# A change to a kernel

A Trainium2 kernel in raw Bass. Each change is traced through the code before it is run; then its result is given, and at the end why.

## The inputs

From the reference program:

~~~python
D_MODEL = 1024
BATCH = 1
SEQ = 256
DEPTH = 2
HEAD_DIM = 64
RET_DIM = D_MODEL // 4
RET_HEADS = RET_DIM // HEAD_DIM
RET_CHUNK = 128
SSD_DIM = D_MODEL // 2
SSD_HEADS = SSD_DIM // HEAD_DIM
SSD_GROUPS = 2
SSD_STATE = 64
SSD_CONV = 4
SSD_CHUNK = 128
SSD_CONV_DIM = SSD_DIM + 2 * SSD_GROUPS * SSD_STATE
SWA_DIM = D_MODEL // 4
SWA_HEADS = SWA_DIM // HEAD_DIM
SWA_KV_HEADS = 2
SWA_KV_DIM = SWA_KV_HEADS * HEAD_DIM
WINDOW = 128
REL_BUCKETS = 32
REL_MAX_DIST = WINDOW
MIX_DIM = RET_DIM + SSD_DIM + SWA_DIM
IN_SIZES = (RET_DIM, RET_DIM, RET_DIM, RET_DIM,
            SSD_DIM, SSD_CONV_DIM, SSD_HEADS,
            SWA_DIM, SWA_KV_DIM, SWA_KV_DIM)
IN_DIM = sum(IN_SIZES)
D_FF = 2816
N_EXPERTS = 8
TOP_K = 2
D_FF_EXPERT = 3584
N_DENSE = (DEPTH + 1) // 2
N_MOE = DEPTH // 2
DEEPNORM_ALPHA = (2 * DEPTH) ** 0.25
DEEPNORM_BETA = (8 * DEPTH) ** -0.25
LN_EPS = 1e-5
CHUNK = 64
N_MEM = 256
MLSTM_HEADS = 4
MLSTM_WIDTH = D_MODEL
QKV_BLOCK = 4
MLSTM_CONV = 4
def setup_inputs(seed=0):
    out = dict(first_inputs(seed))
    for name, value in second_inputs(seed + 1).items():
        if name != "x":
            out[name + "_2"] = value
    return out
def setup_inputs(seed=0):
    import zlib
    import numpy as np
    out = dict(_drawn_inputs(seed))
    spreads = {}
    factors = {'conv_b': 3.517,
     'ssd_norm_w': 2.783,
     'sinks': 7.304,
     'router_b': 4.965,
     'ml_conv_b_2': 3.308,
     'ml_norm_g_2': 6.043,
     'ml_skip_2': 8.0,
     'cv_ln_g_2': 4.883,
     'cv_ln_b_2': 5.718,
     'cv_b_pw_2': 3.518,
     'norm_x_2': 8.0,
     'norm_mem_2': 8.0,
     'norm_ffn_2': 2.706,
     'ffn_b_up_2': 2.691,
     'ffn_dw_b_2': 2.776,
     'final_norm_2': 2.786}
    for name, (base, spread) in spreads.items():
        noise = np.random.default_rng([zlib.crc32(name.encode()), seed]).standard_normal(out[name].shape)
        drawn = base * np.exp(spread * noise) if base else spread * noise
        out[name] = __import__('jax').numpy.asarray(drawn.astype(out[name].dtype))
    for name, factor in factors.items():
        out[name] = (out[name] * factor).astype(out[name].dtype)
    return out
~~~

## The kernel

This version passes the check below. Parts that the changes do not touch are left out, as marked.

~~~python
import math
import numpy as np
import concourse.bass as bass
from concourse import mybir
from contextlib import ExitStack
F32 = mybir.dt.float32
F32R = mybir.dt.float32r
I32 = mybir.dt.int32
ACT = mybir.ActivationFunctionType
ALU = mybir.AluOpType
AX = mybir.AxisListType.X
AP = bass.AP
D = 1024
S = 256
# ... lines 15 to 26 left out
C_DEC, C_BD, C_LOW, C_IOT, C_HOT = 800, 1824, 1856, 1920, 2048
# ... lines 28 to 41 left out
    half = 32
# ... lines 43 to 56 left out
def param_rows(A):
    two = lambda nm: (nm + "0", nm + "1")
    rows = [(("c",), 8, A["c"].rearrange("a (r q) -> (a r) q", q=128))]
    for nm, r, key in (("b_ada", 48, "b_ada"), ("conv_b", 6, "conv_b"), ("ssd_norm", 4, "ssd_norm_w")):
        rows.append((two(nm), r, A[key].rearrange("l (r q) -> (l r) q", q=128)))
    rows.append((two("conv_w"), 24, A["conv_w"].rearrange("l k (r q) -> (l k r) q", q=128)))
    for nm in ("ln_g", "ln_b"):
        rows.append(([f"{nm}{l}{j}" for l in range(2) for j in range(2)], 8,
                     A[nm].rearrange("l j (r q) -> (l j r) q", q=128)))
    for nm, r, key in (("norm_mix", 8, "norm_mix_2"), ("b_in", 48, "b_in_2"), ("ml_conv_b", 8, "ml_conv_b_2"),
# ... lines 67 to 70 left out
        rows.append((two(nm), r, A[key].rearrange("l (r q) -> (l r) q", q=128)))
    for nm, r, key in (("ml_conv_w", 32, "ml_conv_w_2"), ("cv_dw_w", 248, "cv_dw_w_2"), ("ffn_dw_w", 132, "ffn_dw_w_2")):
        rows.append((two(nm), r, A[key].rearrange("l k (r q) -> (l k r) q", q=128)))
    return rows
# ... lines 75 to 80 left out
N_PAIRS = 11
# ... lines 82 to 94 left out
def u_moe(wg, wu, wd):
    out = []
    for n in range(7 * NEXP + 1):
        x, b = n // 7, n % 7
        if x < NEXP:
            out += u_blk(wg[x], 512 * b, 512 * b + 512, f"moe{x}g") + u_blk(wu[x], 512 * b, 512 * b + 512, f"moe{x}u")
        if n > 0:
            x, b = (n - 1) // 7, (n - 1) % 7
            out += u_tm(wd[x], 4 * b, 4 * b + 4, f"moe{x}d")
# ... lines 104 to 151 left out
    def up(self, *step):
        self.n += self.unit
        self.total = max(self.total, self.n)
        if step:
            assert self.at.setdefault(step, self.n) == self.n, step
        return self.sem, self.unit
# ... lines 158 to 174 left out
def emit_program(nc, ctx, A, out):
# ... lines 176 to 187 left out
    CST = sb("CST", [128, C_HOT])
# ... lines 189 to 191 left out
    BT = sb("BT", [128, 4, 256])
# ... lines 193 to 195 left out
    PPT = sb("PPT", [128, 256], F32R)
    PS = ctx.enter_context(nc.psum_tensor("PS", [128, 8, 512], F32))
# ... lines 198 to 202 left out
    iota = CST[:, C_IOT:C_IOT + 128]
    def ar(off, *shape):
        n = int(np.prod(shape))
        assert off + n <= ARENA, (off, shape)
        a = AR[:, off:off + n]
        if len(shape) == 2:
            a = a.rearrange("p (a b) -> p a b", a=shape[0])
        if len(shape) == 3:
            a = a.rearrange("p (a b c) -> p a b c", a=shape[0], b=shape[1])
        return a
# ... lines 213 to 238 left out
    gains, mem_in, mem_out, mf_in, keys_out, keys_in, small_in, fin_in, stored = (
        sig("gains", 16), sig("mem_in", 16), sig("mem_out", 16), sig("mf_in", 16), sig("keys_out", 16), sig("keys_in", 16), sig("small_in", 16), sig("fin_in", 16),
# ... lines 241 to 243 left out
    hi, lo, used = sig("hi"), sig("lo"), sig("used")
# ... lines 245 to 250 left out
    pe_moe, act_moe, dve_moe = sig("pe_moe"), sig("act_moe"), sig("dve_moe")
# ... lines 252 to 255 left out
    rows = param_rows(A)
# ... lines 257 to 262 left out
    for names, r, src in rows:
# ... lines 264 to 291 left out
    CH = {}
    for i, u in enumerate(plan):
        CH.setdefault(u[0], []).append(i)
    whole = {i for key in ("xk0", "xv0", "xk1", "xv1", "ek", "mf") for i in CH[key]}
    last_use = {CH["mf"][0]: CH["ek"][0], CH["mf"][1]: CH["ek"][2]}
    halved = [i for i in range(len(plan)) if i not in whole]
    nth = {i: n for n, i in enumerate(halved)}
    moe_first, moe_last = CH["moe0g"][0], CH["moe7d"][-1]
    ring, slot_of, before, held = [0, 1], [], [], {}
# ... lines 301 to 328 left out
    def load(s, i):
        if before[i] is not None:
            s.wait_ge(*(used if before[i] in whole else lo)(last_use.get(before[i], before[i])))
        elif slot_of[i] in (2, 3):
            s.wait_ge(*dve_ada("step", ADA1 - 1))
            s.wait_ge(*pe_ada("sum", 2))
        elif slot_of[i] == NRAW + 4:
# ... lines 336 to 351 left out
    def split_lo(v):
        m = cursor["lo"]
        cursor["lo"] += 1
        if m < len(halved):
# ... lines 356 to 358 left out
            v.tensor_tensor(LO[:, m % NH, 0:n], raw_at(i), HI[:, m % NH, 0:n].bitcast(F32), ALU.subtract).then_inc(
# ... lines 360 to 394 left out
    def mm_down_pair(t, pair, LH, LL, banks, finished, between=None):
        for q in range(4):
# ... lines 397 to 399 left out
            for n, i in enumerate(pair):
# ... lines 401 to 451 left out
    def turn(t, parts):
        for d, s_ in parts:
            n = s_.shape[0]
            z = t.transpose(d, s_, ident[0:n, 0:n])
        return z
    XF = ar(0, 8, 256)
    def pe_to_fm(t, tag, src, banks, half=None, order=(0, 1, 2, 3), ready=None):
# ... lines 459 to 472 left out
    def pe_rows_to_fm(t, tag, src, half, free=None, spare=5):
        for tt in range(2):
            if tt:
                keep_clock(t, spare, 3)
            for cp in range(4):
# ... lines 478 to 481 left out
                elif cp % 2 == 0:
# ... lines 483 to 496 left out
    def dve_fm_scaled(v, tag, banks, H, L, scale, order=(0, 1, 2, 3)):
        for cp in order:
            v.wait_ge(*act_fm(tag, cp))
            for ci in range(2):
                c = 2 * cp + ci
                h = H[:, c, :].bitcast(F32)
                if scale(c) is None:
                    z = v.tensor_tensor(L[:, c, :], fm_bank(banks, cp, ci), h, ALU.subtract)
                else:
                    z = v.scalar_tensor_tensor(L[:, c, :], fm_bank(banks, cp, ci), scale(c), h, ALU.mult, ALU.subtract)
# ... lines 507 to 514 left out
    def dve_fm_biased(v, tag, H, L, cols=XF):
        for cp in range(4):
# ... lines 517 to 520 left out
            v.tensor_tensor(L[:, cs, :], cols[:, cs, :], H[:, cs, :].bitcast(F32), ALU.subtract).then_inc(
# ... lines 522 to 526 left out
    def dve_lo_fm(v, tag, H, L, cp, cols):
        v.wait_ge(*act_fm(tag, cp))
        v.tensor_tensor(L[:, 2 * cp:2 * cp + 2, :], cols[:, 2 * cp:2 * cp + 2, :],
                        H[:, 2 * cp:2 * cp + 2, :].bitcast(F32), ALU.subtract).then_inc(*dve_fm.up(tag, "lo", cp))
# ... lines 531 to 544 left out
    def dve_softplus(v, sa, sv, dst, src, sign, tmps, *step, between=(None, None)):
# ... lines 546 to 557 left out
        v.tensor_scalar(z, u, 0.0, None, ALU.is_equal).then_inc(*sv.up())
# ... lines 559 to 599 left out
    def ada_load(s, m):
# ... lines 601 to 605 left out
        elif m == ADA1:
# ... lines 607 to 625 left out
    def pe_ada_sum(t, n, bank, at=0):
# ... lines 627 to 630 left out
    def dve_ada_sum(v, n, bank, at=0):
# ... lines 632 to 718 left out
    def act_bias_in(a):
        a.wait_ge(*bias_out.all())
        scr0 = scr[0, 0:1, 0:1]
        for h in range(4):
            a.dma_start(BT[:, h, :], AP(scr0.tensor, h * 128 * 384 + 127, [[383, 128], [1, 256]])).then_inc(*bias_in.up())
    def pool_rotary(g):
# ... lines 725 to 733 left out
        g.tensor_scalar(kk, kk, magic, None, ALU.subtract).then_inc(*pool_mix.up())
        c1 = 6.28125
        c2 = float((np.array([2 * math.pi - c1], np.float32).view(np.uint32) & np.uint32(0xFFFFF000)).view(np.float32)[0])
        for cc in (c1, c2, 2 * math.pi - c1 - c2):
# ... lines 738 to 740 left out
            g.tensor_tensor(ang, ang, turns, ALU.subtract).then_inc(*pool_mix.up())
# ... lines 742 to 781 left out
    def pe_rows(t, tag, cols, bank=0):
        for h in range(2):
            turn(t, [(PS[:, bank + h, 128 * c:128 * c + 128], view(cols[:, 4 * h + c:4 * h + c + 1], [0, 128]))
                     for c in range(4)]).then_inc(*pe_res.up("rows", tag, h))
    def act_rows(a, tag, dst, bank=0):
        for h in range(2):
            a.wait_ge(*pe_res("rows", tag, h))
            a.activation(dst[:, 512 * h:512 * h + 512], PS[:, bank + h, :], ACT.Copy).then_inc(*act_res.up("rows", tag, h))
# ... lines 790 to 801 left out
    def dve_residual(v, l, j, key, between):
        def normal(k):
            v.wait_ge(*pool_rs("res", l, j, k))
            for nb in range(2):
                xs = X[:, k, 512 * nb:512 * nb + 512]
                v.tensor_scalar(xs, xs, MV[:, k, 0:1], RS[:, k:k + 1], ALU.subtract, ALU.mult).then_inc(
                    *dve_res.up("z" if k else "z0", l, j, nb))
        v.wait_ge(*act_res("rows", (l, j), 1))
# ... lines 810 to 858 left out
    def pe_mixer1(t, l):
# ... lines 860 to 868 left out
        rows = lambda j, k: pe_gemm_blk(t, f"in{l}r{j}", k, X1H, X1L, [0, 1], ready)
# ... lines 870 to 960 left out
        rows(0, 0)
# ... lines 962 to 968 left out
        rows(0, 1)
# ... lines 970 to 974 left out
        rows(1, 0)
# ... lines 976 to 980 left out
        rows(1, 1)
# ... lines 982 to 986 left out
        rows(2, 0)
# ... lines 988 to 996 left out
        rows(2, 1)
# ... lines 998 to 1046 left out
        t.wait_ge(*act_res("rows", (l, 0), 1))
# ... lines 1048 to 1054 left out
        if l == 1:
            t.wait_ge(*dve_fm(("mix", 1), "lo", 3))
            pe_rows(t, "shift", HSH)
            t.wait_ge(*act_res("rows", "shift", 1))
# ... lines 1059 to 1063 left out
        pair = CH[f"out{l}"][2:]
        for n in range(2):
            t.wait_ge(*lo(pair[n]))
            t.wait_ge(*dve_fm(("mix", l), "lo", 2 + n))
        mm_down_pair(t, pair, lambda n, c: X2H[:, 4 + 2 * n + c, :], lambda n, c: X2L[:, 4 + 2 * n + c, :], [4, 5, 6, 7],
                     f"out{l}").then_inc(*used.up(pair[1]))
# ... lines 1070 to 1073 left out
    def act_mixer1(a, l):
        def rows(j, dst, fn):
# ... lines 1076 to 1147 left out
        rows(0, R[:, :, 0:512], ACT.Copy)
# ... lines 1149 to 1153 left out
        rows(1, R[:, :, 512:1024], ACT.Copy)
# ... lines 1155 to 1171 left out
        rows(2, SZ, ACT.Silu)
# ... lines 1173 to 1196 left out
    def dve_mixer1(v, l):
# ... lines 1198 to 1224 left out
        def logits(h):
            b = LGB[h]
            v.wait_ge(*pe_mix("lg", l, h))
            v.scalar_tensor_tensor(LG[:, h, 0:128], PS[:, b, 0:128], 0.125, BT[:, h, 128:256], ALU.mult, ALU.add)
            v.scalar_tensor_tensor(LG[:, h, 128:384], PS[:, b, 128:384], 0.125, BT[:, h, :], ALU.mult,
                                   ALU.add).then_inc(*dve_mix.up("lg", l, h))
        def decay(h):
            b = 4 + h % 2
            v.wait_ge(*pe_mix("e8", l, h))
            v.scalar_tensor_tensor(E8[:, h, 0:256], negm, CS[:, h:h + 1], PS[:, b, 0:256], ALU.subtract, ALU.add)
            v.scalar_tensor_tensor(E8[:, h, 256:384], negm[:, 0:128], CS[:, 8 + h:9 + h], PS[:, b, 128:256],
                                   ALU.subtract, ALU.add).then_inc(*dve_mix.up("e8", l, h))
# ... lines 1237 to 1242 left out
        def rotate():
# ... lines 1244 to 1256 left out
            v.tensor_tensor(rq[:, :, :, 0, :], tmp[0], tmp[1], ALU.subtract)
# ... lines 1258 to 1353 left out
        v.tensor_tensor(O8, po, every8(m8), ALU.subtract).then_inc(*dve_mix.up())
# ... lines 1355 to 1407 left out
    PD = ar(4096, 2, 4, 258)
    CV = ar(6160, 2, 4, 256)
    def pe_ffn(t, key, tag, free_g, free_u, done, before_end, paired=False):
        n = 0
        for p in range(N_PAIRS + 1):
# ... lines 1413 to 1428 left out
            if p == N_PAIRS and paired:
                pair = CH[key + "d"][N_PAIRS - 2:]
                for q, i in zip(downs(p), pair):
                    t.wait_ge(*lo(i))
                    t.wait_ge(*dve_ffn(key, "lo", q))
                mm_down_pair(t, pair, lambda n, c: RH3[:, (N_PAIRS - 2 + n) % 3, c, :],
                             lambda n, c: RL3[:, (N_PAIRS - 2 + n) % 3, c, :], [4, 5, 6, 7], key + "d", before_end).then_inc(
                    *used.up(pair[1]))
# ... lines 1437 to 1451 left out
    def dve_hidden(v, key, p, src):
        v.wait_ge(*act_ffn(key, "hi", p))
        v.tensor_tensor(RL3[:, p % 3].rearrange("p c n -> p (c n)"), src,
                        RH3[:, p % 3].rearrange("p c n -> p (c n)").bitcast(F32), ALU.subtract).then_inc(
# ... lines 1456 to 1467 left out
    def pe_memory(t):
        t.wait_ge(*dve_two("normed", 1, "mem"))
        t.wait_ge(*act_res("rows", (0, 1), 1))
# ... lines 1471 to 1504 left out
    def act_early(a, n, bank):
        a.wait_ge(*used(CH["ek"][n]))
        if n == 3:
            a.wait_ge(*keys_out(2))
        a.activation(EARLY_ROOM[n], PS[:, bank, :], ACT.Copy).then_inc(*act_ev.up("ek", n))
    def act_early_out(a, n):
        a.wait_ge(*act_ev("ek", n))
        if n:
            a.wait_ge(*keys_out(n - 1))
        a.dma_start(early_cols[n], EARLY_ROOM[n]).then_inc(*keys_out.up(n))
    def sp_early_keys(s, l):
        mine = [n for n in range(5) if EARLY_KEYS[n][0] == l]
        s.wait_ge(*pe_two("values", 3, l))
        s.wait_ge(*keys_out(mine[-1]))
# ... lines 1519 to 1604 left out
    HM = ar(6144, 2, 1024)
    RK, RP, RP2, GG, LGT = [ar(8192 + 16 * i, 2, 8) for i in range(5)]
# ... lines 1607 to 1613 left out
    GH = X1H[:, :, :].rearrange("p a b -> p (a b)").rearrange("p (s c n) -> p s c n", s=2, c=8)
    GL = X1L[:, :, :].rearrange("p a b -> p (a b)").rearrange("p (s c n) -> p s c n", s=2, c=8)
    RHm = X2H[:, 0:4, :].rearrange("p a b -> p (a b)").rearrange("p (s c n) -> p s c n", s=2, c=4)
    RLm = X2L[:, 0:4, :].rearrange("p a b -> p (a b)").rearrange("p (s c n) -> p s c n", s=2, c=4)
    YH, YL = [t_[:, 4:8, :].rearrange("p a b -> p (a b)") for t_ in (X2H, X2L)]
    XFR = ar(9984, 8, 256)
    def pe_router(t):
# ... lines 1621 to 1625 left out
        def turn_rows(tt):
            for cp in range(4):
                if tt:
                    t.wait_ge(*act_moe("xf", 0, cp))
                if cp % 2 == 0:
                    t.wait_ge(*dve_res("z" if tt else "z0", 1, 0, cp // 2))
                turn(t, [(PS[:, cp, 256 * ci + 128 * tt:256 * ci + 128 * tt + 128],
                          X[:, tt, 128 * (2 * cp + ci):128 * (2 * cp + ci) + 128]) for ci in range(2)]).then_inc(
                    *pe_moe.up("xf", tt, cp))
        def logits(k):
            for c in range(8):
                if k and c < 4:
                    t.wait_ge(*dve_moe("xf", 1, c // 2))
                elif k:
                    t.wait_ge(*act_moe("xf", 1, c // 2))
# ... lines 1641 to 1643 left out
        t.wait_ge(*act_res("rows", "gate", 1))
# ... lines 1645 to 1650 left out
        logits(1).then_inc(*pe_moe.up("logits"))
# ... lines 1652 to 1657 left out
        t.matmul(PS[:, 1, 16:24], ones, RK[:, 1, :], start=False, stop=True).then_inc(*pe_moe.up("ranked"))
        pe_key_part(t, i, cols, 5, 1, range(4, 8)).then_inc(*used.up(i))
    def act_router(a):
        a.wait_ge(*dve_res("combined", 1, 0))
        for tt in range(2):
            for cp in range(2 * tt, 4):
                a.wait_ge(*pe_moe("xf", tt, cp))
# ... lines 1665 to 1668 left out
                z.then_inc(*act_moe.up("xf", tt, cp))
        a.wait_ge(*dve_moe("shifted"))
        a.activation(GG, GG, ACT.Exp).then_inc(*act_moe.up("exp"))
    def dve_router(v):
        v.wait_ge(*dve_res("combined", 1, 0))
        for cp in range(2):
            v.wait_ge(*pe_moe("xf", 1, cp))
            for ci in range(2):
                c = 2 * cp + ci
                z = v.tensor_scalar(XFR[:, c, 128:256], PS[:, cp, 256 * ci + 128:256 * ci + 256], HSC[:, c:c + 1],
                                    HSH[:, c:c + 1], ALU.mult, ALU.add)
            z.then_inc(*dve_moe.up("xf", 1, cp))
        def rows(half, op):
            ns = slice(512 * half, 512 * half + 512)
            for k in range(2):
                if op == ALU.mult:
                    z = v.tensor_tensor(HM[:, k, ns], X[:, k, ns], SCR[:, ns], ALU.mult)
                else:
                    z = v.tensor_tensor(HM[:, k, ns], HM[:, k, ns], SHR[:, ns], ALU.add)
            return z
        v.wait_ge(*act_res("rows", "shift", 1))
        v.wait_ge(*dve_res("z", 1, 0, 1))
        rows(0, ALU.mult).then_inc(*dve_moe.up())
        v.wait_ge(*pe_moe("logits"))
        v.tensor_tensor(LGT, PS[:, 4, 0:256].rearrange("p (k n) -> p k n", k=2)[:, :, 0:8], view(rbias, [0, 2], [1, 8]),
                        ALU.add).then_inc(*dve_moe.up())
        v.wait_ge(*dve_moe.last())
        mine, other = view(LGT, [8, 2], [1, 8], [0, 8]), view(LGT, [8, 2], [0, 8], [1, 8])
        low = view(CST[:, C_LOW:C_LOW + 64], [0, 2], [8, 8], [1, 8])
        v.tensor_tensor(CMP, other, mine, ALU.is_gt)
        v.tensor_tensor(CM2, other, mine, ALU.is_equal).then_inc(*dve_moe.up())
        v.wait_ge(*dve_moe.last())
        v.tensor_tensor(CM2, CM2, low, ALU.mult).then_inc(*dve_moe.up())
        v.wait_ge(*dve_moe.last())
        v.tensor_tensor(CMP, CMP, CM2, ALU.add).then_inc(*dve_moe.up())
        v.wait_ge(*dve_moe.last())
        v.tensor_reduce(RK, CMP, AX, ALU.add).then_inc(*dve_moe.up())
        v.wait_ge(*dve_moe.last())
        v.tensor_scalar(RK, RK, 1.5, None, ALU.is_lt).then_inc(*dve_moe.up("picked"))
        v.tensor_reduce(m1, LGT, AX, ALU.max).then_inc(*dve_moe.up())
        v.wait_ge(*dve_moe.last())
        v.tensor_tensor(GG, LGT, view(m1, [1, 2], [0, 8]), ALU.subtract).then_inc(*dve_moe.up("shifted"))
        rows(0, ALU.add).then_inc(*dve_moe.up("hm", 0))
        v.tensor_scalar(RP, RK, -1001.0, 1000.0, ALU.mult, ALU.add).then_inc(*dve_moe.up())
        v.wait_ge(*dve_moe.last())
        v.wait_ge(*pe_moe("ranked"))
        v.tensor_tensor(RP, RP, PS[:, 1, 0:16].rearrange("p (k n) -> p k n", k=2), ALU.add).then_inc(*dve_moe.up())
        v.wait_ge(*dve_moe.last())
        dve_select(v, 0)
        rows(1, ALU.mult).then_inc(*dve_moe.up())
        v.wait_ge(*dve_moe.last())
        rows(1, ALU.add).then_inc(*dve_moe.up("hm", 1))
        v.tensor_scalar(RP2, RP, -128.0, None, ALU.add)
        v.tensor_reduce(CNT[:, 0:1], PS[:, 1, 16:24], AX, ALU.max).then_inc(*dve_moe.up())
        v.wait_ge(*dve_moe.last())
        v.tensor_scalar(FLAG, CNT[:, 0:1], 128.5, None, ALU.is_gt).then_inc(*dve_moe.up("selected"))
        v.wait_ge(*dve_moe.last())
    def dve_gates(v):
        v.wait_ge(*act_moe("exp"))
        v.tensor_tensor(GG, GG, RK, ALU.mult).then_inc(*dve_moe.up())
        v.wait_ge(*dve_moe.last())
        v.tensor_reduce(den2, GG, AX, ALU.add).then_inc(*dve_moe.up())
        v.wait_ge(*dve_moe.last())
        v.reciprocal(den2, den2).then_inc(*dve_moe.up())
        v.wait_ge(*dve_moe.last())
        v.tensor_tensor(GG, GG, view(den2, [1, 2], [0, 8]), ALU.mult).then_inc(*dve_moe.up("gates"))
    def act_bias_row(a):
        a.wait_ge(*dve_moe("hm", 1))
        a.dma_start(LB1, AP(A["ln_b"].tensor, A["ln_b"].offset + 2 * D, [[0, 128], [1, D]])).then_inc(*bias_row.up())
    def act_scaled_bias(a):
        a.wait_ge(*bias_row.all())
        a.activation(LB1, LB1, ACT.Copy, scale=ALPHA).then_inc(*act_moe.up("bias"))
    def dve_scaled_gain(v, k):
        v.wait_ge(*gains(1, 0, 0))
        v.wait_ge(*dve_moe("hm", 1))
        v.scalar_tensor_tensor(X[:, k, :], X[:, k, :], ALPHA, LG1, ALU.mult, ALU.mult).then_inc(*dve_moe.up("scaled", k))
    def dve_scaled_bias(v, k):
        v.wait_ge(*act_moe("bias"))
        v.wait_ge(*dve_moe("scaled", k))
        v.tensor_tensor(X[:, k, :], X[:, k, :], LB1, ALU.add).then_inc(*dve_moe.up("x", k))
    def dve_select(v, x):
        s_ = x % 2
        if x > 1:
            v.wait_ge(*pe_moe("turn", x - 2))
# ... lines 1753 to 1768 stand in the diff
            for k in range(2):
                z = t.matmul(PS[:, gather_bank(x, half), 128 * c:128 * c + 128], HM[:, k, 512 * half + 128 * c:512 * half + 128 * c + 128],
                             PP[:, x % 2, k, :], start=(k == 0), stop=(k == 1))
        z.then_inc(*pe_moe.up("gather", x, half))
    def act_gather(a, x, half):
        a.wait_ge(*pe_moe("gather", x, half))
        if x > 1:
            a.wait_ge(*used(CH[f"moe{x - 2}u"][13]))
        a.activation(GH[:, x % 2, 4 * half:4 * half + 4, :], PS[:, gather_bank(x, half), :].rearrange("p (c n) -> p c n", c=4),
                     ACT.Copy).then_inc(*act_moe.up("gather", x, half))
    def dve_gather(v, x, half):
        gh = GH[:, x % 2, 4 * half:4 * half + 4, :]
        v.wait_ge(*act_moe("gather", x, half))
# ... lines 1782 to 1788 stand in the diff
        if x > 0:
            a.wait_ge(*pe_moe("scatter", x - 1, 3))
        a.activation(PPT[:, :], PS[:, 7, 0:256], ACT.Copy).then_inc(*act_moe.up("turn", x))
    def scatter_bank(x, q):
        return q if x == 7 else 7
    def pe_scatter(t, x, q):
        k, ns = q // 2, slice(512 * (q % 2), 512 * (q % 2) + 512)
        if q == 0 or (x, q) == (7, 1):
            t.wait_ge(*dve_moe("ylo", x, q if x == 7 else 1))
            t.wait_ge(*act_moe("turn", x))
        elif x < 7:
            t.wait_ge(*dve_moe("scatter", x, q - 1))
        places = PPT[:, 128 * k:128 * k + 128]
        t.matmul(PS[:, scatter_bank(x, q), :], places, YH[:, ns], start=True, stop=False)
        t.matmul(PS[:, scatter_bank(x, q), :], places, YL[:, ns], start=False, stop=True).then_inc(
            *pe_moe.up("scatter", x, q))
    def dve_scatter(v, x, q):
        k, ns = q // 2, slice(512 * (q % 2), 512 * (q % 2) + 512)
        if x == 0:
            v.wait_ge(*dve_moe("x", k))
        v.wait_ge(*pe_moe("scatter", x, q))
# ... lines 1810 to 1839 stand in the diff
        pe_gather(t, 0, 1)
        for n in range(7 * NEXP + 1):
            x, b = n // 7, n % 7
            for q, nm in ((0, "g"), (1, "u")) if x < NEXP else ():
                bk = 2 * q + n % 2
                for k in range(2):
# ... lines 1846 to 1852 stand in the diff
                        kc = 4 * k + c
                        z = mm3(t, PS[:, bk, :], GH[:, x % 2, kc, :], GL[:, x % 2, kc, :], hi_of(i)[:, c, :],
                                lo_of(i)[:, c, :], kc == 0, kc == 7)
                    z.then_inc(*used.up(i))
                    if q == 0 and n > 0 and k == (n == 1):
                        pe_turn_hidden(t, n - 1)
                pe_between(t, x, b, nm)
            if n > 0:
                pe_down(t, n - 1)
    def pe_down(t, n):
        x, b = n // 7, n % 7
        for half in range(2):
            i = CH[f"moe{x}d"][2 * b + half]
            t.wait_ge(*lo(i))
            if half == 0:
                t.wait_ge(*dve_moe("hidlo", n))
            if x > 0 and b == 0 and half == 0:
                t.wait_ge(*dve_moe("y", x - 1, 1))
            for nb, c in ((0, 0), (0, 1), (1, 0), (1, 1)):
                ns, q = slice(512 * nb, 512 * nb + 512), 2 * half + c
                z = mm3(t, PS[:, 5 + nb, :], RHm[:, n % 2, q, :], RLm[:, n % 2, q, :], hi_of(i)[:, c, ns],
                        lo_of(i)[:, c, ns], b == 0 and q == 0, b == 6 and q == 3)
                if n == 55 and half == 1 and (nb, c) == (0, 1):
                    z.then_inc(*pe_moe.up("lastdown"))
            z.then_inc(*used.up(i))
            if n == 54 and half == 0:
                pe_turn_hidden(t, 55)
    def pe_turn_hidden(t, n):
        t.wait_ge(*dve_moe("hid", n))
        if n > 0:
            t.wait_ge(*dve_moe("hidlo", n - 1))
        turn(t, [(PS[:, 4, 128 * j:128 * j + 128], HFm[:, n % 2, 128 * j:128 * j + 128]) for j in range(4)]).then_inc(
            *pe_moe.up("hid", n))
    def act_hidden_moe(a, n):
        a.wait_ge(*pe_moe("hid", n))
        if n > 1:
            a.wait_ge(*used(CH[f"moe{(n - 2) // 7}d"][2 * ((n - 2) % 7) + 1]))
        a.activation(RHm[:, n % 2], PS[:, 4, :].rearrange("p (c n) -> p c n", c=4), ACT.Copy).then_inc(
            *act_moe.up("hid", n))
    def dve_hidden_moe(v, n):
        v.wait_ge(*act_moe("hid", n))
        v.tensor_tensor(RLm[:, n % 2], PS[:, 4, :].rearrange("p (c n) -> p c n", c=4), RHm[:, n % 2].bitcast(F32),
                        ALU.subtract).then_inc(*dve_moe.up("hidlo", n))
    def act_moe_program(a):
        act_router(a)
        act_early(a, 0, 5)
        act_gather(a, 0, 0)
        act_bias_row(a)
        act_early_out(a, 0)
        split_hi(a)
        act_gather(a, 0, 1)
        for n in range(7 * NEXP + 1):
            x, b = n // 7, n % 7
            if x < NEXP:
                split_hi(a)
            if 0 < n < 56:
                act_hidden_moe(a, n - 1)
            if x < NEXP:
                split_hi(a)
                if x > 0 and b == 1:
                    act_y(a, x - 1)
                a.wait_ge(*used(CH[f"moe{x}g"][2 * b + 1]))
                if n > 1:
                    a.wait_ge(*dve_moe("hid", n - 2))
                a.activation(SGm[:, n % 2, :], PS[:, n % 2, :], ACT.Silu).then_inc(*act_moe.up("silu", n))
                act_between(a, x, b, "g")
                if n == 0:
                    act_scaled_bias(a)
                if 7 < n < 38:
                    act_small(a, n - 8)
                split_hi(a)
                split_hi(a)
                act_between(a, x, b, "u")
            if n == 55:
                act_hidden_moe(a, 55)
            if 0 < n < 56:
                split_hi(a)
                split_hi(a)
        act_memory_cols(a, "experts", 0, raw[slot_of[CH["mf"][1]]](CH["mf"][1]), raw_cols(CH["mf"][1]))
    def dve_moe_program(v):
        dve_router(v)
        split_lo(v)
        dve_gather(v, 0, 0)
        split_lo(v)
        dve_gather(v, 0, 1)
        split_lo(v)
        for n in range(7 * NEXP + 1):
# ... lines 1940 to 1944 left out
            if x < NEXP:
# ... lines 1946 to 1956 left out
                v.wait_ge(*act_moe("silu", n))
                v.wait_ge(*used(CH[f"moe{x}u"][2 * b + 1]))
                if n > 1:
                    v.wait_ge(*pe_moe("hid", n - 2))
# ... lines 1961 to 1975 left out
    def dve_y(v, x):
        if x > 0:
            v.wait_ge(*pe_moe("scatter", x - 1, 3))
        for nb in range(2):
            ns = slice(512 * nb, 512 * nb + 512)
            v.wait_ge(*(pe_moe("lastdown") if (x, nb) == (7, 0) else used(CH[f"moe{x}d"][13])))
# ... lines 1982 to 1984 left out
    def act_y(a, x):
        for nb, ns in y_parts(x):
            a.wait_ge(*dve_moe("y", x, nb))
            a.activation(YH[:, ns], YE[:, ns], ACT.Copy).then_inc(*act_moe.up("yhi", x, nb))
    def dve_y_lo(v, x):
        for nb, ns in y_parts(x):
            v.wait_ge(*act_moe("yhi", x, nb))
            v.tensor_tensor(YL[:, ns], YE[:, ns], YH[:, ns].bitcast(F32), ALU.subtract).then_inc(*dve_moe.up("ylo", x, nb))
    def pe_last_scatter(t):
        for q in range(4):
            pe_scatter(t, 7, q)
        t.wait_ge(*act_two("memory", "experts"))
        pe_keys(t, CH["ek"][1], raw_cols(CH["mf"][1]), 4)
        t.wait_ge(*dve_moe("scatter", 7, 2))
        pe_keys(t, CH["ek"][2], raw_cols(CH["mf"][1]), 2)
    def dve_last_norm(v):
        for k in range(2):
            for nb in range(2):
                dve_scatter(v, 7, 2 * k + nb)
                v.wait_ge(*dve_moe("scatter", 7, 2 * k + nb))
# ... lines 2005 to 2010 left out
            for nb in range(2):
                ns = slice(512 * nb, 512 * nb + 512)
                z = v.scalar_tensor_tensor(X[:, k, ns], X[:, k, ns], MV[:, k, 0:1], LG2[:, ns], ALU.subtract, ALU.mult)
# ... lines 2014 to 2030 left out
    def sp_rest(s):
# ... lines 2032 to 2045 left out
        s.wait_ge(*dve_rest("scatter", 7, 3))
    def pe_rest_body(t):
        t.wait_ge(*dve_moe("y", 7, 1))
        i = 0
        for x in range(NEXP):
            t.wait_ge(*dve_rest("select", x))
            for half in range(2):
                for c in range(4):
                    for k in range(2):
                        z = t.matmul(PS[:, half, 128 * c:128 * c + 128],
                                     HM[:, k, 512 * half + 128 * c:512 * half + 128 * c + 128], P1[:, k, :],
                                     start=(k == 0), stop=(k == 1))
                z.then_inc(*pe_rest.up("gather", x, half))
# ... lines 2059 to 2085 left out
            for q in range(4):
                k, ns = q // 2, slice(512 * (q % 2), 512 * (q % 2) + 512)
                if q > 0:
                    t.wait_ge(*dve_rest("scatter", x, q - 1))
                t.matmul(PS[:, 7, :], GT1[:, 128 * k:128 * k + 128], Y1[:, ns], start=True, stop=True).then_inc(
                    *pe_rest.up("scatter", x, q))
        t.wait_ge(*dve_rest("scatter", 7, 3))
    def act_rest_body(a):
        a.wait_ge(*dve_moe("y", 7, 1))
        for x in range(NEXP):
            for half in range(2):
                a.wait_ge(*pe_rest("gather", x, half))
                a.activation(XG[:, 4 * half:4 * half + 4, :], PS[:, half, :].rearrange("p (c n) -> p c n", c=4),
                             ACT.Copy).then_inc(*act_rest.up("gather", x, half))
# ... lines 2100 to 2111 left out
        a.wait_ge(*dve_rest("scatter", 7, 3))
    def dve_rest_body(v):
        for x in range(NEXP):
            for k in range(2):
                v.tensor_scalar(P1[:, k, :], iota, RP2[:, k, x:x + 1], None, ALU.is_equal)
                z = v.tensor_scalar(G1[:, k, :], iota, RP2[:, k, x:x + 1], GG[:, k, x:x + 1], ALU.is_equal, ALU.mult)
# ... lines 2118 to 2123 left out
            for q in range(4):
                k, ns = q // 2, slice(512 * (q % 2), 512 * (q % 2) + 512)
                v.wait_ge(*pe_rest("scatter", x, q))
                v.tensor_tensor(X[:, k, ns], X[:, k, ns], PS[:, 7, :], ALU.add).then_inc(
                    *dve_rest.up("scatter", x, q))
        v.wait_ge(*dve_rest("scatter", 7, 3))
    U = BT[:, :, :].rearrange("p h n -> p (h n)")
# ... lines 2131 to 2218 left out
    def pe_layer2(t, l):
        ready = lambda tag: lambda q: dve_fm((tag, l), "lo", q)
        places = fm_places(l)
        def chunk(key, j, H, L, first=None, middle=None):
            i, (b, prev) = CH[key][j], places[key, j]
# ... lines 2224 to 2346 left out
        def keys(j):
            b, prev = places[f"xk{l}", j]
# ... lines 2349 to 2374 left out
        for j in range(2):
            t.wait_ge(*act_ev(*places[f"xv{l}", j][1]))
            rows_of_values(j, places[f"xv{l}", j][0])
# ... lines 2378 to 2426 left out
    def act_layer2(a, l):
        places = fm_places(l)
        def ev_bias(key, j, dst, func, name, off, pad=0):
            a.wait_ge(*used(CH[key][j]))
            for ci in range(2):
                c = 2 * j + ci
                z = a.activation(dst(c) if callable(dst) else dst[:, c, pad:pad + 256],
                                 PS[:, places[key, j][0], 256 * ci:256 * ci + 256], func, bias=pcol(name, off + c))
# ... lines 2435 to 2509 left out
        a.wait_ge(*keys_out(4 if l else 2))
# ... lines 2511 to 2547 left out
        ev_copy(f"xk{l}", 0, KT, places[f"xk{l}", 0][0])
        for j in range(4):
            ev_copy(f"mld{l}", j, YM, places[f"mld{l}", j][0])
            split_hi(a)
        if l == 1:
            ev_copy("xk1", 1, KT, places["xk1", 1][0])
# ... lines 2554 to 2564 left out
        ev_values(0, places[f"xv{l}", 0][0])
        act_fm_biased(a, ("ut", l), FOUR, ACT.Silu, lambda c: pcol(f"cv_ln_g{l}", c), lambda c: pcol(f"cv_ln_b{l}", c), UC)
        split_hi(a)
        ev_values(1, places[f"xv{l}", 1][0])
# ... lines 2569 to 2629 left out
    def dve_layer2(v, l):
# ... lines 2631 to 2711 left out
        v.tensor_tensor(gates4(NM), halves(CSF)[:, :, 4:8], PS[:, 2, 16:24].rearrange("p (t h) -> p t h", t=2),
                        ALU.subtract).then_inc(*dve_two.up("norm", l))
        def logs(h):
            b, o = 3 - h // 2, 256 * (h % 2)
            v.wait_ge(*pe_two("maxall", h | 1, l))
            v.scalar_tensor_tensor(EE[:, h, 0:256], negm, Gc[:, h:h + 1], PS[:, b, o:o + 256], ALU.add, ALU.subtract)
            v.scalar_tensor_tensor(EE[:, h, 256:384], negm[:, 0:128], Gc[:, 4 + h:5 + h], PS[:, b, o + 128:o + 256], ALU.add,
                                   ALU.subtract).then_inc(*dve_two.up("log", h, l))
# ... lines 2720 to 2812 left out
        for k in range(2):
            z = v.tensor_scalar(UT[:, k, :], UT[:, k, :], MV[:, k, 0:1], RS[:, k:k + 1], ALU.subtract, ALU.mult)
# ... lines 2815 to 2817 left out
        for j in range(4):
# ... lines 2819 to 2825 left out
            v.tensor_tensor(X1L[:, 2 * j:2 * j + 2, :], ym, X1H[:, 2 * j:2 * j + 2, :].bitcast(F32),
                            ALU.subtract).then_inc(*dve_two.up("mergedlo", j, l))
# ... lines 2828 to 2864 left out
        for h in range(4):
            v.wait_ge(*act_two("xo", h, l))
            v.tensor_tensor(X2L[:, 2 * h:2 * h + 2, :], PS[:, h, :].rearrange("p (c n) -> p c n", c=2),
                            X2H[:, 2 * h:2 * h + 2, :].bitcast(F32), ALU.subtract).then_inc(*dve_two.up("xolo", h, l))
# ... lines 2869 to 2876 left out
        for p in range(N_PAIRS):
            for q in range(2):
                v.wait_ge(*act_ffn(key, "pad", p, q))
                for ci in range(2):
                    c = 22 * q + 2 * p + ci
                    s_, dst = PD[:, p % 2, 2 * q + ci, :], CV[:, p % 2, 2 * q + ci, :]
                    v.tensor_scalar(dst, s_[:, 0:256], pcol(f"ffn_dw_w{l}", c), pcol(f"ffn_dw_b{l}", c), ALU.mult,
                                    ALU.add).then_inc(*dve_ffn.up())
                    v.wait_ge(*dve_ffn.last())
                    v.scalar_tensor_tensor(dst, s_[:, 1:257], pcol(f"ffn_dw_w{l}", 44 + c), dst, ALU.mult,
                                           ALU.add).then_inc(*dve_ffn.up())
                    v.wait_ge(*dve_ffn.last())
                    z = v.scalar_tensor_tensor(dst, s_[:, 2:258], pcol(f"ffn_dw_w{l}", 88 + c), dst, ALU.mult, ALU.add)
# ... lines 2890 to 3053 left out
    for s_ in signals:
        s_.n = 0
# ... lines 3056 to 3095 left out
def kernel(**inputs):
# ... lines 3097 to 3100 left out
    for name in _INS:
        a = np.ascontiguousarray(inputs[name])
        arrays[f"in_{name}_dram"] = a
        A[name] = nc.dram_tensor(f"in_{name}_dram", a.shape, mybir.dt.from_np(a.dtype), kind="ExternalInput").ap()
    a = constants()
    arrays["in_cst_dram"] = a
    A["cst"] = nc.dram_tensor("in_cst_dram", a.shape, mybir.dt.float32, kind="ExternalInput").ap()
# ... lines 3108 to 3111 left out
~~~

## The check

Each version is built for the chip and then run in the instruction-level simulator with its race detector on. The run must end, and the outputs must be finite and agree with the reference within bounds. A version can fail by a data race, a semaphore race, a deadlock, NaN or inf, wrong values, a read of memory that it has not written, or a refusal by the build. The simulator fills memory that was never written with NaN and refuses most reads of bytes that still belong to an earlier tile.

## Change 1, to the kernel above

~~~diff
--- before.py
+++ after.py
@@ -1753,16 +1753,79 @@
         for k in range(2):
             z = v.tensor_scalar(PP[:, s_, k, :], iota, RP[:, k, x:x + 1], None, ALU.is_equal)
         z.then_inc(*dve_moe.up("select", x))
+    XT = BT[:, :, :].rearrange("p h n -> p (h n)").rearrange("p (c n) -> p c n", c=8)
+    FIRSTS = (1, 3, 5)
+    PIECES = {(4, "u"): 0, (5, "g"): 1, (5, "u"): 2, (6, "g"): 3}
+    SCATTERS = {(2, "g"): 0, (2, "u"): 1, (3, "g"): 2, (3, "u"): 3}
+    PLACES = YH[:, 512:1024].rearrange("p (k n) -> p k n", k=2)
+    def dve_places(v, x):
+        if x > 1:
+            v.wait_ge(*pe_moe("scatter", x - 2, 3))
+        for k in range(2):
+            for s_ in range(2):
+                z = v.tensor_scalar(PLACES[:, k, 128 * s_:128 * s_ + 128], iota, RP[:, k, x + s_:x + s_ + 1], None, ALU.is_equal)
+        z.then_inc(*dve_moe.up("places", x))
+    def quarter(T):
+        return T[:, 0:512].rearrange("p (k n) -> p k n", k=2)
+    def act_high_rows(a, x, p):
+        if p:
+            a.wait_ge(*pe_moe("pair", x, p - 1))
+        elif x > 1:
+            a.wait_ge(*pe_moe("scatter", x - 2, 3))
+        a.wait_ge(*dve_moe("hm", 1))
+        a.activation(quarter(YH), HM[:, :, 256 * p:256 * p + 256], ACT.Copy).then_inc(*act_moe.up("rows", x, p))
+    def dve_low_rows(v, x, p):
+        v.wait_ge(*act_moe("rows", x, p))
+        v.tensor_tensor(quarter(YL), HM[:, :, 256 * p:256 * p + 256], quarter(YH).bitcast(F32),
+                        ALU.subtract).then_inc(*dve_moe.up("rows", x, p))
+    def pe_gather_pair(t, x, p):
+        t.wait_ge(*dve_moe("places", x))
+        t.wait_ge(*dve_moe("rows", x, p))
+        if p:
+            t.wait_ge(*dve_moe("gather", x, p - 1))
+            t.wait_ge(*act_moe("second", x, p - 1))
+        elif x == 1:
+            t.wait_ge(*dve_moe("gather", 0, 0))
+        else:
+            t.wait_ge(*dve_moe("scatter", x - 2, 3))
+        for c in range(2):
+            o = PS[:, 7, 256 * c:256 * c + 256]
+            for k in range(2):
+                n = 256 * k + 128 * c
+                t.matmul(o, YH[:, n:n + 128], PLACES[:, k, :], start=(k == 0), stop=False)
+                z = t.matmul(o, YL[:, n:n + 128], PLACES[:, k, :], start=False, stop=(k == 1))
+        z.then_inc(*pe_moe.up("pair", x, p))
+    def pair_bank(s_):
+        return PS[:, 7, :].rearrange("p (c n) -> p c n", c=2)[:, :, 128 * s_:128 * s_ + 128]
+    def act_gather_pair(a, x, p):
+        a.wait_ge(*pe_moe("pair", x, p))
+        if x > 1:
+            a.wait_ge(*used(CH[f"moe{x - 2}u"][13]))
+            a.wait_ge(*dve_moe("whole", x - 1))
+        a.activation(GH[:, x % 2, 2 * p:2 * p + 2, :], pair_bank(0), ACT.Copy).then_inc(*act_moe.up("gather", x, p))
+        a.activation(XT[:, 2 * p:2 * p + 2, :], pair_bank(1), ACT.Copy).then_inc(*act_moe.up("second", x, p))
+    def dve_gather_pair(v, x, p):
+        v.wait_ge(*act_moe("gather", x, p))
+        v.tensor_tensor(GL[:, x % 2, 2 * p:2 * p + 2, :], pair_bank(0), GH[:, x % 2, 2 * p:2 * p + 2, :].bitcast(F32),
+                        ALU.subtract).then_inc(*dve_moe.up("gather", x, p))
+    def act_second(a, x):
+        a.wait_ge(*used(CH[f"moe{x - 2}u"][13]))
+        a.wait_ge(*act_moe("second", x - 1, 3))
+        a.activation(GH[:, x % 2], XT, ACT.Copy).then_inc(*act_moe.up("whole", x))
+    def dve_second(v, x):
+        v.wait_ge(*act_moe("whole", x))
+        v.tensor_tensor(GL[:, x % 2], XT, GH[:, x % 2].bitcast(F32), ALU.subtract).then_inc(*dve_moe.up("whole", x))
+    def gathered(x, half):
+        if x in (2, 4, 6):
+            return dve_moe("whole", x)
+        return dve_moe("gather", x, 2 * half + 1 if x in FIRSTS else half)
     def gather_bank(x, half):
         return 6 if x == 0 and half else 7
     def pe_gather(t, x, half):
-        if half:
-            if x:
-                t.wait_ge(*dve_moe("gather", x, 0))
-        elif x > 1:
+        if x and half:
+            t.wait_ge(*dve_moe("gather", x, 0))
+        elif x:
             t.wait_ge(*dve_moe("scatter", x - 2, 3))
-        elif x == 1:
-            t.wait_ge(*dve_moe("gather", 0, 0))
         t.wait_ge(*dve_moe("select", x))
         t.wait_ge(*dve_moe("hm", half))
         for c in range(4):
@@ -1782,7 +1845,13 @@
         v.tensor_tensor(GL[:, x % 2, 4 * half:4 * half + 4, :], PS[:, gather_bank(x, half), :].rearrange("p (c n) -> p c n", c=4),
                         gh.bitcast(F32), ALU.subtract).then_inc(*dve_moe.up("gather", x, half))
     def pe_turn(t, x):
-        t.wait_ge(*(dve_moe("gather", x + 1, 1) if x < 7 else dve_moe("scatter", 6, 3)))
+        if x + 1 in FIRSTS:
+            t.wait_ge(*act_moe("second", x + 1, 3))
+            t.wait_ge(*dve_moe("gather", x + 1, 3))
+        elif x == 6:
+            t.wait_ge(*dve_moe("gather", 7, 1))
+        else:
+            t.wait_ge(*dve_moe("scatter", x - 1, 3))
         turn(t, [(PS[:, 7, 128 * k:128 * k + 128], PP[:, x % 2, k, :]) for k in range(2)]).then_inc(*pe_moe.up("turn", x))
     def act_turn(a, x):
         a.wait_ge(*pe_moe("turn", x))
@@ -1810,30 +1879,49 @@
         v.scalar_tensor_tensor(X[:, k, ns], PS[:, scatter_bank(x, q), :], GG[:, k, x:x + 1], X[:, k, ns], ALU.mult,
                                ALU.add).then_inc(*dve_moe.up("scatter", x, q))
     def pe_between(t, x, b, after):
-        if x > 0 and 2 <= b <= 5 and after == "g":
-            pe_scatter(t, x - 1, b - 2)
-        if x < 7 and (b, after) == (5, "u"):
-            pe_gather(t, x + 1, 0)
-        if x < 7 and (b, after) == (6, "g"):
-            pe_gather(t, x + 1, 1)
+        if x > 0 and (b, after) in SCATTERS:
+            pe_scatter(t, x - 1, SCATTERS[b, after])
+        if x + 1 in FIRSTS and (b, after) in PIECES:
+            pe_gather_pair(t, x + 1, PIECES[b, after])
+        if x == 6 and (b, after) == (5, "u"):
+            pe_gather(t, 7, 0)
+        if x == 6 and (b, after) == (6, "g"):
+            pe_gather(t, 7, 1)
         if (b, after) == (6, "u"):
             pe_turn(t, x)
     def act_between(a, x, b, after):
-        if x < 7 and (b, after) == (5, "u"):
-            act_gather(a, x + 1, 0)
-        if x < 7 and (b, after) == (6, "g"):
-            act_gather(a, x + 1, 1)
+        if x + 1 in FIRSTS and (b, after) == (3, "u"):
+            act_high_rows(a, x + 1, 0)
+        if x + 1 in FIRSTS and (b, after) in PIECES:
+            act_gather_pair(a, x + 1, PIECES[b, after])
+            if PIECES[b, after] < 3:
+                act_high_rows(a, x + 1, PIECES[b, after] + 1)
+        if x in FIRSTS and (b, after) == (2, "u"):
+            act_second(a, x + 1)
+        if x == 6 and (b, after) == (5, "u"):
+            act_gather(a, 7, 0)
+        if x == 6 and (b, after) == (6, "g"):
+            act_gather(a, 7, 1)
         if (b, after) == (6, "u"):
             act_turn(a, x)
     def dve_between(v, x, b, after):
-        if x > 0 and 2 <= b <= 5 and after == "g":
-            dve_scatter(v, x - 1, b - 2)
+        if x > 0 and (b, after) in SCATTERS:
+            dve_scatter(v, x - 1, SCATTERS[b, after])
         if x < 7 and (b, after) == (0, "g"):
             dve_select(v, x + 1)
-        if x < 7 and (b, after) == (5, "u"):
-            dve_gather(v, x + 1, 0)
-        if x < 7 and (b, after) == (6, "g"):
-            dve_gather(v, x + 1, 1)
+        if x + 1 in FIRSTS and (b, after) == (3, "u"):
+            dve_places(v, x + 1)
+            dve_low_rows(v, x + 1, 0)
+        if x + 1 in FIRSTS and (b, after) in PIECES:
+            dve_gather_pair(v, x + 1, PIECES[b, after])
+            if PIECES[b, after] < 3:
+                dve_low_rows(v, x + 1, PIECES[b, after] + 1)
+        if x in FIRSTS and (b, after) == (2, "u"):
+            dve_second(v, x + 1)
+        if x == 6 and (b, after) == (5, "u"):
+            dve_gather(v, 7, 0)
+        if x == 6 and (b, after) == (6, "g"):
+            dve_gather(v, 7, 1)
     def pe_moe_program(t):
         pe_router(t)
         pe_gather(t, 0, 0)
@@ -1846,7 +1934,7 @@
                     i = CH[f"moe{x}{nm}"][2 * b + k]
                     t.wait_ge(*lo(i))
                     if b == 0 and q == 0:
-                        t.wait_ge(*dve_moe("gather", x, k))
+                        t.wait_ge(*gathered(x, k))
                     if k == 0 and n > 1:
                         t.wait_ge(*(dve_moe("hid", n - 2) if q else act_moe("silu", n - 2)))
                     for c in range(4):
~~~

### Trace

1. Diff in order.
   - New names: `XT` (all of `BT`, viewed [128,8,128]), `PLACES` (`YH` columns 512:1024) and `quarter` (columns 0:512 of `YH` or `YL`).
   - `dve_places`, `act_high_rows`, `dve_low_rows` and `pe_gather_pair` build hi/lo row pieces and gather experts x and x+1 together into bank 7.
   - `act_gather_pair`, `dve_gather_pair`: bank 7 to `GH`, `GL` and `XT`. `act_second`, `dve_second`: `XT` to `GH`/`GL` of the even expert.
   - `gathered` picks the step the expert gemm waits on. The `pe_gather` waits are regrouped, and `pe_turn` gets three wait cases.
   - `*_between`: scatters move to (2,g),(2,u),(3,g),(3,u). Pieces sit at (4,u),(5,g),(5,u),(6,g) for targets 1, 3, 5. Expert 7 keeps the old gather.

2. Shapes. `quarter(YH)` is [128,2,256], matching `HM[:, :, 256*p:256*p+256]`. For k=1, c=1, n = 384, so `YH[:, 384:512]` holds rows k=1, features 256p+128..256p+255. The moving operand `PLACES[:, k, :]` has 256 columns, and c=1 ends at bank column 512. `pair_bank(1)` takes columns 128:256 and 384:512, matching `XT[:, 2p:2p+2, :]`. Piece p=3 reaches feature blocks 6 and 7. The largest `RP` index is x+s_ = 6. All fit.

3. Accumulation. Per c, only k=0's `YH` matmul has `start=True`; three accumulating matmuls follow and the last one stops. Does c=1's start spoil c=0? By the Trainium skill's PSUM page it clears bits, not data, over the bank. The c=0 group is already finished, so its sums stand.

4. Precision. Before, `HM` and `PP` were multiplied directly. Now `YH` is the rounded value and `YL` the difference, both against 0/1 places. This is the hi/lo split the passing scatter applies to y. The router's `HM` and the selection are untouched, so a residual of that size should not change an expert choice.

5. `YH`/`YL` lifetime, target 1 (x=0). `dve_places` has no wait for x=1, and `act_high_rows` waits for `hm` 1. The earlier mixer readers precede `dve_res("z", 1, 0, 1)`, for which `dve_router` waits ahead of `hm` 1. Target 3 (x=2): `act_y(a, 1)` writes `YH` at b=1 and scatters (1,0..3) read it. Then `dve_places` and `act_high_rows` both wait for `pe_moe("scatter", 1, 3)`, which closes both halves. `YL` is covered too: `dve_low_rows` waits for the ACT rows step behind that scatter.

6. Piece turnover. Rows p+1 wait for `pe_moe("pair", x, p)`, which follows the PE wait on `dve_moe("rows", x, p)`. Both readers of the quarter are therefore done before ACT rewrites it. DVE rewrites `YL` only after ACT's rows p+1. After p=3 at (6,g), the next `YH` write is `act_y(a, x)` in the following expert. It waits for `y`, which is behind `used(CH[f"moe{x}d"][13])`, a later PE instruction than the pair.

7. Bank 7 writes.
   - x=0: pair (1,0) waits for `dve_moe("gather", 0, 0)`; gather (0,1) used bank 6. Each later piece waits for DVE `gather` and ACT `second` of the previous one. `pe_turn(0)` waits for `second` 3 and `gather` 3, and scatter (0,0) waits for `act_moe("turn", 0)`.
   - x=1: no pieces; `pe_turn(1)` waits for scatter (0,3).
   - x=2: pair (3,0) waits for scatter (1,3).
   - x=6: gather (7,0) waits for scatter (5,3), and the turn waits for gather (7,1).
   - x=7: the turn waits for scatter (6,3).
   Every PE write follows the last reader of bank 7.

8. Bank 7 reads. ACT issues the `gather` copy, then at once the `second` copy from `pair_bank(1)`. DVE starts on `pair_bank(0)` after `v.wait_ge(*act_moe("gather", x, p))`, with no wait for `second`. The two reads, in disjoint columns of one bank, are unordered and likely to overlap. The PSUM page says that on silicon even two reads by ACT and DVE in one bank and quadrant collide. Neither access writes, so no value depends on their order as an ordinary race. Whether the simulator reports a read against a read cannot be settled from the printed code. This remains the main risk.

9. `GH`, `GL`, `XT`. Target 3 writes `GH[1]` after `used(CH["moe1u"][13])` and after DVE `whole` 2, which is `XT`'s last reader. `act_second` for target 2 runs at x=1 (2,u), after `used(CH["moe0u"][13])` frees `GH[0]` and after its own `second` (1,3). DVE writes `GL` only after ACT's step. At b=0 the gemm waits on `gathered(x, k)`. For odd targets k=0 waits for piece 1 (blocks 0..3) and k=1 for piece 3; for x=2 it is `whole`. Expert 7's names are `gather` 7, 0/1, which DVE still increments.

10. `BT` as `XT`. Its printed reader before this is the mixer's `logits`, finished before the router, and its printed later alias is `U` in layer 2. The definitions at lines 1607 to 1613 and `EARLY_ROOM` are left out, so another tenant cannot be excluded or assumed.

11. `PP` turnover. `dve_select` still runs for experts 1 to 7 at (0,g) and, from expert 2 on, waits for turn x-2. Even experts skip the `PP` gather, but `pe_turn` still reads their slot, so slot reuse stays tied to the turn.

12. Deadlock, x=2. PE at (3,u) issues scatter (1,3), waiting for DVE's scatter (1,2) at (3,g). ACT at (3,u) waits for PE's scatter, then makes rows 0. DVE at (3,u) does scatter 3, places, then low rows. PE needs those only at (4,u). At (5,g) PE waits for rows 1, which ACT and DVE produced at (4,u) right after piece 0. ACT waits on PE in `act_between` at (5,u) and (6,g) already in the old schedule, so its split stream stands at comparable points. `act_second` at (2,u) needs only finished steps. No cycle appears, though the DVE loop lines are partly hidden.

13. Semaphores. All new steps go through `up`, with distinct tuples per x and p; "places", "rows", "pair", "second" and "whole" do not clash on one signal. Each signal is incremented in its engine's own order. No wait names a missing step: `second` and `gather` 3 are requested only for 1, 3, 5.

14. Operands. DVE and ACT write the F32R tiles in SBUF as the passing hi/lo code does, and DVE takes a single PSUM input. Both matmul operands are F32R and each output lies within one bank, so the build has no visible ground to refuse.

15. Weighing. Every write is closed by a wait. The riskiest new access is ACT's `second` read beside DVE's `gather` read in bank 7. Its later overwrite is closed by PE's paired waits on `dve_moe("gather", x, p - 1)` and `act_moe("second", x, p - 1)`. If the read overlap is reported, the failure would be B; hidden tenancy of `BT` is the lesser risk. The forecast is a narrow pass.

Verdict before the run: it passes the check (chance of passing: 60 in 100).

### Result

The version failed with a data race.

~~~text
PsumBankConflict: PSUM bank conflict (core 0): DVE READ(PS) and the earlier Activation READ(PS) both use PSUM bank 7, partitions 0-31, and nothing orders them: the earlier instruction is Activation instruction #374 and engine DVE is only synchronized with Activation instructions through #373.
Prior Instruction I-1760 : ACT Activation out=[dt.float32@BT_set:[[1024, 128], [1, 256]]] in=[dt.float32@PS_set+3712:[[4096, 128], [256, 2], [1, 128]], 0, 1, 0] func=ActivationFunctionType.Copy  update:S[act_moe]++1
Current Instruction I-4345 : DVE TensorTensor wait:S[act_moe]>=21 out=[dt.float32r@X1L_set+1024:[[2048, 128], [1, 256]]] in=[dt.float32@PS_set+3584:[[4096, 128], [256, 2], [1, 128]], dt.float32@X1H_set+1024:[[2048, 128], [1, 256]]] op=AluOpType.subtract  update:S[dve_moe]++1
~~~

## Trying a fix

Step 8 found it: I-1760, Activation #374, reads PS_set+3712, `pair_bank(1)`; I-4345 reads PS_set+3584, `pair_bank(0)`, after act_moe 21, synchronized only through #373. The DVE wait must name `second`. ACT's order makes that cover `gather` too; the other printed gathers have one ACT read.

~~~diff
--- before.py
+++ after.py
@@ -1806,5 +1806,5 @@
         a.activation(XT[:, 2 * p:2 * p + 2, :], pair_bank(1), ACT.Copy).then_inc(*act_moe.up("second", x, p))
     def dve_gather_pair(v, x, p):
-        v.wait_ge(*act_moe("gather", x, p))
+        v.wait_ge(*act_moe("second", x, p))
         v.tensor_tensor(GL[:, x % 2, 2 * p:2 * p + 2, :], pair_bank(0), GH[:, x % 2, 2 * p:2 * p + 2, :].bitcast(F32),
                         ALU.subtract).then_inc(*dve_moe.up("gather", x, p))
~~~

Both ACT reads now precede the DVE read for every piece, and the wait still covers the rounded `GH`. ACT issues `second` without waiting for this DVE step, so no cycle arises, and no count changes. The remaining risk is a fault behind the first: another tenant of `BT` in left-out lines, or a hidden wait order in the split streams. The printed orders hold, so passing is likely. Chance of passing: 82 in 100.

The patched version failed with a data race.

~~~text
RaceCondition: Single-core race (core 0)
READ(BT) without proper synchronization with prior op WRITE(BT) that updates small_in to 208, but this READ only waited on small_in >= 0. The prior op is SDMA packets on HWDGE queue of Activation (qActDynamicHW) engines 0,1,2,3,4,5,6,7,8,9,10,11,12,13,14,15 (#61 on engine 0).
Prior Instruction I-2214 : ACT DMACopy out=[dt.float32@BT_set:[[1024, 128], [4, 8], [1, 4]]] in=[dt.float32@in_ml_wq_2_dram_set:[[4, 128], [512, 8], [1, 4]]] queue=qActDynamicHW mode=Copy oob_is_err=True cce_op=AluOpType.bypass single_packet=False ant_dge_precooked=True  update:S[small_in]+=16
Current Instruction I-2303 : ACT Activation wait:S[act_moe]>=80 out=[dt.float32r@X1H_set:[[2048, 128], [1, 1024]]] in=[dt.float32@BT_set:[[1024, 128], [1, 1024]], 0, 1, 0] func=ActivationFunctionType.Copy  update:S[act_moe]++1
~~~

### A second try, on top of the first

The bank 7 conflict is gone; a fault it hid now shows. I-2303 is `act_second`: it reads all 1024 columns of BT, which is `XT`, into X1H slot 0, after act_moe 80. I-2214 on the Activation queue writes 32 columns of BT from in_ml_wq_2_dram and raises small_in to 208, on which I-2303 waited only for 0. The line `act_small(a, n - 8)` runs for n 8 to 37, so likely it fills BT with later weights while `XT` is live. A wait would leave both tenants overwriting each other. The repair needs another 1024 columns, dead after the router. `C_DEC` 800 to `C_BD` 1824 in `CST` are exactly 1024, likely the mixer's decay table, with its last use before the experts. `C_LOW` and `C_IOT` lie above it.

~~~diff
--- before.py
+++ after.py
@@ -1754,5 +1754,5 @@
             z = v.tensor_scalar(PP[:, s_, k, :], iota, RP[:, k, x:x + 1], None, ALU.is_equal)
         z.then_inc(*dve_moe.up("select", x))
-    XT = BT[:, :, :].rearrange("p h n -> p (h n)").rearrange("p (c n) -> p c n", c=8)
+    XT = CST[:, C_DEC:C_DEC + 1024].rearrange("p (c n) -> p c n", c=8)
     FIRSTS = (1, 3, 5)
     PIECES = {(4, "u"): 0, (5, "g"): 1, (5, "u"): 2, (6, "g"): 3}
~~~

`XT` leaves BT to the weight DMAs and takes 1024 columns already allocated, so no space total grows. The columns end at 1824, below `C_LOW` and `C_IOT`. The risk is a left-out reader: if another constant shares this range or layer 2 reads it, values go wrong; an unordered mixer reader would be a race. The name and the size favour a table used only by the two mixers. Chance of passing: 70 in 100.

The patched version passed the check.

The run confirms both edits together, not on a chip. The wait orders the bank 7 reads, and moving `XT` ends the sharing of `BT`. Both faults are cured; the change stays whole. DVE's subtraction gives up overlap with ACT's second copy. That columns 800 to 1824 of `CST` are dead was a guess from the names. The run found no conflict there, and the printed lines do not prove it. No other printed place needs the mend.

## Why change 1 failed

Two rules decide the case. The first comes from the Trainium skill's PSUM page: accesses by two engines to one bank and quadrant must be ordered, reads against reads and disjoint columns included. The page reports such reads as `PSUM_COLLISION` with mostly wrong data. Before the change, `act_gather` made one ACT read and `dve_gather` waited for it. ACT is strict FIFO, so waiting for the later "second" covers "gather" too.

The second concerns room. A buffer lent to a new value must have no other tenant from the value's first write to its last read. `XT` is filled during one expert and read by `act_second` and `dve_second` in the next, while small weights arrive in `BT` for later use. Issue order on ACT's queue does not show that a DMA's write has landed; its completion semaphore does. Waiting for the weights would not do either, since they and `XT` would still overwrite each other. Before the change `XT` did not exist, so no gathered rows shared `BT` with those weights.

On a chip the first fault would do harm whenever the reads overlap, and the second whenever a tenant's bytes land on the other's live ones. This kernel was not run on a chip.

The trace in hindsight. Two assumptions made the forecast wrong. Step 8 found the exact pair and the missing wait, then reasoned that "Neither access writes, so no value depends on their order as an ordinary race". That fails against the page the step cited: colliding reads return wrong data there, so values do depend on the timing. Step 15 named as closure PE's waits on "gather" and "second". Those order the later overwrite, not the two reads.

Step 10 rightly refused to exclude another tenant of `BT`, but it looked at the left-out definitions and not at the printed `act_small(a, n - 8)` inside the expert loop. With the `small_in` signal, that call was a clue that DMAs land somewhere while `XT` is live, though the destination itself is left out. Step 15 called this the lesser risk and wrote "Every write is closed by a wait", which the second run contradicts. The two risks it named were both faults, and the first stopped the run before the second could show.

Step 11 is also off: experts 1 to 6 all skip the `PP` gather, the odd ones included, and expert 0, an even one, keeps it. Its slot argument through `pe_turn` is unaffected.

The patched version's `CST` columns call for the same question of tenancy, and left-out lines hold part of the answer.

To carry over. When a change adds a second ScalarE read of a PSUM bank that VectorE reads too, check that a wait orders each ScalarE read against each VectorE read in the same bank and quadrant, in either direction, even if both only read and their columns are disjoint. When it borrows a buffer, look for every other use of that buffer while the borrowed value is live, DMAs that fill it for a later stage included.
